# A change to a kernel

A Trainium2 kernel in raw Bass for eight cores. Each change is traced through the code before it is run; then its result is given, and at the end why.

## The inputs

From the reference program:

~~~python
D_MODEL = 1024
BATCH = 8
SEQ = 2048
DEPTH = 1
DEC_BATCH = 128
DEC_SEQ = 8
PAST_LEN = 16384
PAGE_SIZE = 128
CHUNK = 128
SGU_GROUPS = 4
SGU_WIDTH = D_MODEL // 2
SGU_GROUP_DIM = SGU_WIDTH // SGU_GROUPS
POOL_WINDOWS = (2, 4, 8, 16)
POOL_GROUPS = len(POOL_WINDOWS)
POOL_WIDTH = D_MODEL // 4
POOL_GROUP_DIM = POOL_WIDTH // POOL_GROUPS
POOL_STATE = max(POOL_WINDOWS) - 1
N_MEM = 256
X_HEADS = 4
X_WIDTH = D_MODEL // 4
X_HEAD_DIM = X_WIDTH // X_HEADS
N_BRANCH = 3
D_FF = 4 * D_MODEL
D_IN = 2 * SGU_WIDTH + POOL_WIDTH + X_WIDTH + N_BRANCH * D_MODEL
EPS = 1e-6
kernel_name = "hybrid_gmlp_pool_memxattn_decode_step"
def setup_inputs(seed: int = 0) -> dict:
    key = jax.random.key(seed)
    ks = iter(jax.random.split(key, 32))
    nrm = lambda shape, scale=1.0: jax.random.normal(next(ks), shape, jnp.float32) * scale
    gain = lambda shape: 1.0 + 0.05 * jax.random.normal(next(ks), shape, jnp.float32)
    L = DEPTH
    return {
        "x_prompt": nrm((BATCH, SEQ, D_MODEL)),
        "x_sample": nrm((DEC_BATCH, DEC_SEQ, D_MODEL)),
        "mem_prompt": nrm((BATCH, N_MEM, D_MODEL)),
        "cache_mem_k": nrm((L, DEC_BATCH, N_MEM, X_HEADS, X_HEAD_DIM)),
        "cache_mem_v": nrm((L, DEC_BATCH, N_MEM, X_HEADS, X_HEAD_DIM)),
        "state_pool": nrm((L, DEC_BATCH, POOL_STATE, POOL_WIDTH)),
        "g_mix": gain((L, D_MODEL)),
        "w_in": nrm((L, D_MODEL, D_IN), D_MODEL ** -0.5),
        "g_v": gain((L, SGU_WIDTH)),
        "b_v": nrm((L, SGU_WIDTH), 0.02),
        "w_s": nrm((L, SGU_GROUPS, CHUNK, CHUNK), CHUNK ** -0.5),
        "b_s": gain((L, SGU_GROUPS, CHUNK)),
        "w_pool": nrm((L, POOL_GROUPS, POOL_GROUP_DIM, POOL_GROUP_DIM), POOL_GROUP_DIM ** -0.5),
        "pool_scale": 1.0 + 0.1 * nrm((L, POOL_WIDTH)),
        "g_mem": gain((L, D_MODEL)),
        "w_kv": nrm((L, D_MODEL, 2 * X_WIDTH), D_MODEL ** -0.5),
        "w_out_a": nrm((L, SGU_WIDTH, D_MODEL), SGU_WIDTH ** -0.5),
        "w_out_b": nrm((L, POOL_WIDTH, D_MODEL), POOL_WIDTH ** -0.5),
        "w_out_c": nrm((L, X_WIDTH, D_MODEL), X_WIDTH ** -0.5),
        "w_o": nrm((L, D_MODEL, D_MODEL), D_MODEL ** -0.5),
        "g_ffn": gain((L, D_MODEL)),
        "w_up": nrm((L, D_MODEL, D_FF), D_MODEL ** -0.5),
        "w_down": nrm((L, D_FF, D_MODEL), D_FF ** -0.5),
        "g_final": gain((D_MODEL,)),
    }
~~~

## The kernel

This version passes the check below. Parts that the changes do not touch are left out, as marked.

~~~python
import contextlib
import numpy as np
import ml_dtypes
import concourse.bass as bass
import concourse.mybir as mybir
from concourse.bass_utils import run_bass_kernel_spmd
F32 = mybir.dt.float32
BF16 = mybir.dt.bfloat16
AF = mybir.ActivationFunctionType
ALU = mybir.AluOpType
EPS = 1e-6
NT = 17
TOK = 2176
SPLITS = [(0, 436), (436, 872), (872, 1308), (1308, 1744), (1744, 2176)]
C_MASK, C_GV, C_PS, C_END = 0, 128, 132, 134
B_ID, B_CUR, B_PREV, B_FST, B_SC, B_SS, B_END = 0, 128, 640, 704, 832, 1344, 2368
class Marks:
# ... lines 18 to 20 left out
    def sem(self, kind):
        if kind not in self.sems:
            self.sems[kind] = self.stack.enter_context(self.nc.semaphore(kind))
        return self.sems[kind]
    def up(self, instruction, kind, *key, by=1):
        self.level[kind] = self.level.get(kind, 0) + by
        self.steps[(kind,) + key] = self.level[kind]
        instruction.then_inc(self.sem(kind), by)
    def dma(self, instruction, kind, *key):
        self.up(instruction, kind, *key, by=16)
    def at(self, kind, *key):
        return self.sem(kind), self.known.get((kind,) + key, 1)
def write_program(known):
# ... lines 34 to 46 left out
    wpb = din("wpb", [128, 256])
    cst = din("cst", [128, C_END])
    cb = din("cb", [128, B_END], BF16)
# ... lines 50 to 58 left out
    with stack, nc.allow_non_contiguous_dma(reason="small strided rows"), \
            nc.allow_low_precision(reason="bf16 matmul operands, fp32 accumulate"):
        marks = Marks(nc, stack, known)
        up, at, dma = marks.up, marks.at, marks.dma
# ... lines 63 to 75 left out
        xst = [Xlo[:, i * 1024:(i + 1) * 1024] for i in range(4)]
        xlo16 = Xlo[:, 4096:8192].bitcast(BF16)
        xnA = [xlo16[:, i * 1024:(i + 1) * 1024] for i in range(4)]
# ... lines 79 to 90 left out
        memx = kvs[0].bitcast(F32)
        bvb = kvs[1][:, 1024:2048].bitcast(F32)
        wpf = kvs[1][:, 3072:3584].bitcast(F32)
# ... lines 94 to 100 left out
        cstt = sb("cstt", [128, C_END], F32)
        maskT = cstt[:, C_MASK:C_MASK + 128]
        gvcol = cstt[:, C_GV:C_GV + 4]
        pscol = cstt[:, C_PS:C_PS + 2]
        bnd = sb("bnd", [128, B_SC + 64], BF16)
        ones = bnd[:, B_SC:B_SC + 64]
        identb = bnd[:, B_ID:B_ID + 128]
# ... lines 108 to 110 left out
        gb = sb("gb", [128, 1024], F32)
# ... lines 112 to 126 left out
        def xrow(t):
            return x[t * 128:(t + 1) * 128, :]
        def col(i, n=1):
            return stats[:, i:i + n]
        def s_sq(i, n=1):
            return col(i, n)
        def s_rs(i, n=1):
            return col(19 + i, n)
        def s_bn(t):
            return col(38 + 6 * t, 6)
        lnv = col(140, 34).rearrange("p (t a) -> p t a", a=2)
        def s_lr(t, n=1):
            return col(174 + t, n)
        S_R2, S_SM, S_FN = 191, 208, 216
        NORMS = {t: (t, 1) for t in range(8)}
        NORMS.update({t: (t - t % 2, 2) for t in range(8, 16)})
        NORMS.update({16: (16, 1), 17: (17, 2), 18: (17, 2)})
        def hcols(j):
# ... lines 145 to 152 stand in the diff
            CH["mrg%d" % m] = 4 + m
        for n in range(2):
            CH["wo%d" % n] = 12 + n
        for g in range(4):
            for i in range(2):
                CH["up%d_%d" % (g, i)] = 14 + 4 * g + i
                CH["dn%d_%d" % (g, i)] = 16 + 4 * g + i
        slot_of = {"v": 0, "pq": 1, "u": 2, "kv": 3, "mrg0": 3}
        seq = ["mrg%d" % m for m in range(1, 8)] + ["wo0", "wo1"]
        for g in range(4):
            seq += ["up%d_0" % g, "up%d_1" % g, "dn%d_0" % g, "dn%d_1" % g]
        for i, nm in enumerate(seq):
            slot_of[nm] = i % 4
        def w_mark(nm, half=0):
            return "w%d%s" % (slot_of[nm], "ab"[half]), nm
        def W(nm):
            return slots[slot_of[nm]][:, :].rearrange("p (k c) -> p k c", k=8)
        def mrg_gate(m, k, br):
            return slots[slot_of["mrg%d" % m]][:, (k * 3 + br) * 128:(k * 3 + br + 1) * 128]
        def mrg_out(m, k):
            return slots[slot_of["mrg%d" % m]][:, 3072 + k * 128:3200 + k * 128]
        MERGE = [(m, si) for si in range(2) for m in range(3)]
# ... lines 175 to 180 stand in the diff
            return "q_act" if j < 2 else "q"
        def vh_of(j):
            return apre[:, :, 1536:2048] if j == 1 else vh
        def probs_of(j):
            return probs2 if j >= 2 else probs
        def rd_of(j, hp):
            return ([fA[6], fE][hp][:]) if j < 2 else xst[1 + hp][:, 0:512]
        def samp_of(g):
            return xst[3 - 3 * (g % 2)]
        def samp16(g):
            return samp_of(g)[:, :].bitcast(BF16)
        def tm_of(j, g):
# ... lines 193 to 202 left out
        def tensor_program(pe):
# ... lines 204 to 231 left out
            def T(t):
                b = take(("tr", t), (HT_BY[t], t))
                pe.wait_ge(*at("xn", t))
                up(transposed(b, xnA[t % 4]), "mm_tr", t)
            def TM(i):
                b = take(("tr", 17 + i), ("hmT", i))
                pe.wait_ge(*at("xn", 17 + i))
                up(transposed(b, kvs[1][:, i * 2048:i * 2048 + 1024]), "mm_tr", 17 + i)
            def V(t, parts=(0, 1)):
                w = W("v")
                if 0 in parts:
                    b = take(("v", t), ("gv", t))
                    if t < 8:
                        pe.wait_ge(*at(HT_BY[t], t))
                    if t == 0:
                        pe.wait_ge(*at(*w_mark("v", 0)))
                if 1 in parts and t == 0:
                    pe.wait_ge(*at(*w_mark("v", 1)))
                b = place[("v", t)]
                ins = chain(b[:, :], lambda k: hT[:, k, t * 128:(t + 1) * 128], lambda k: w[:, k, :], 8, 4 * parts[0], 4 * parts[-1] + 4)
                if 1 in parts:
                    up(ins, "mm_v", t)
            def P(t, parts=(0, 1)):
                w = W("pq")
                if 0 in parts:
                    take(("p", t), ("pout", t) if t >= 15 else ("plo", t))
                    if t == 0:
                        pe.wait_ge(*at(*w_mark("pq", 0)))
                    if 8 <= t < 16:
                        pe.wait_ge(*at(HT_BY[t], t))
                if 1 in parts and t == 0:
                    pe.wait_ge(*at(*w_mark("pq", 1)))
# ... lines 264 to 267 left out
            def Q(j, parts=(0, 1)):
                w = W("pq")
                c0, c1 = hcols(j)
                if j == 4:
                    pe.wait_ge(*at(HT_BY[16], 16))
                for ft in range(2):
                    if 0 in parts:
                        take(("q", j, ft), (q_by(j), j, ft))
                    b = place[("q", j, ft)]
                    ins = chain(b[:, 0:c1 - c0], lambda k: w[:, k, 256 + ft * 128:256 + (ft + 1) * 128], lambda k: hT[:, k, c0:c1],
                                8, 4 * parts[0], 4 * parts[-1] + 4)
                    if 1 in parts:
                        up(ins, "mm_q", j, ft)
            def bc(tab, o, n, g):
                return tab[:, o + g * n:o + (g + 1) * n]
            def WIN(j):
                c0, c1 = hcols(j)
                pe.wait_ge(*at("plo", btiles(j)[-1]))
                if j == 0:
                    pe.wait_ge(*at("d_bnd"))
                if j == 4:
                    pe.wait_ge(*at("sth"))
                    pe.wait_ge(*at("d_bnds"))
                for ft in range(2):
                    b = take(("win", j, ft), ("pm", j, ft))
                    for t in btiles(j):
                        pr = prs if t == 16 else prt[t % 5]
                        o = 0 if j == 4 else (t % 4) * 128
                        if j == 4:
                            jobs = [(o, [(pr[:, hl * 256:hl * 256 + 256], lambda g: bc(bnds, 0, 128, g)) for hl in range(2)] +
                                     [(sth[0:120, c, hl, :], lambda g, c=c: bnds[0:120, 512 + c * 512 + g * 128:640 + c * 512 + g * 128])
                                      for c in range(2) for hl in range(2)])]
                        elif t == 0:
                            f0 = lambda g: bnd[:, B_FST + g * 32:B_FST + g * 32 + 16]
                            f1 = lambda g: bnd[:, B_FST + g * 32 + 16:B_FST + g * 32 + 32]
                            jobs = [(0, [(pr[:, 0:256], f0), (pr[:, 0:256], f1), (pr[:, 256:512], f0)]),
                                    (16, [(pr[:, hl * 256:hl * 256 + 256], lambda g: bc(bnd, B_CUR, 128, g)[:, 16:128]) for hl in range(2)])]
                        else:
                            pp = prt[(t - 1) % 5]
                            jobs = [(o, [(pr[:, hl * 256:hl * 256 + 256], lambda g: bc(bnd, B_CUR, 128, g)) for hl in range(2)] +
                                     [(pp[:, hl * 256:hl * 256 + 256], lambda g: bnd[:, B_PREV + g * 16:B_PREV + g * 16 + 16]) for hl in range(2)])]
# ... lines 309 to 315 left out
            def U(j, g, parts=(0, 1)):
                w = W("u")
                c0, c1 = hcols(j)
                if 0 in parts:
                    take(("u", j, g), ("ug", j, g))
                    if j == 0 and g == 0:
                        pe.wait_ge(*at(*w_mark("u", 0)))
                if 1 in parts and j == 0 and g == 0:
                    pe.wait_ge(*at(*w_mark("u", 1)))
                b = place[("u", j, g)]
                ins = chain(b[:, 0:c1 - c0], lambda k: w[:, k, g * 128:(g + 1) * 128], lambda k: hT[:, k, c0:c1], 8, 4 * parts[0], 4 * parts[-1] + 4)
                if 1 in parts:
                    up(ins, "mm_u", j, g)
# ... lines 329 to 357 left out
            def S(j, hp):
                c0, c1 = hcols(j)
                if j == 0:
                    pe.wait_ge(*at("kT"))
                pe.wait_ge(*at(q_by(j), j, hp))
                for mc in range(2):
                    for hh in range(2):
                        b = take(("s", j, hp, mc, hh), ("pr", j, hp, mc, hh))
                        up(mm(b[:, :], kT_p[hh * 64:(hh + 1) * 64, hp, mc * 128:(mc + 1) * 128], oT[hh * 64:(hh + 1) * 64, hp, c0:c1], True, True),
                           "mm_s", j, hp, mc, hh)
# ... lines 368 to 494 left out
            T(0)
            warm(3)
            V(0, (0,))
            T(1)
            V(1, (0,))
            T(2)
            V(0, (1,))
            V(1, (1,))
            T(3)
            V(2)
            T(4)
            V(3)
            T(5)
            V(4)
            T(6)
            V(5)
            T(7)
# ... lines 512 to 522 left out
            U(0, 0)
            U(0, 1)
            MIX(0, 0)
            U(0, 2)
            MIX(0, 1)
            T(8)
            U(0, 3)
            MIX(0, 2)
            U(1, 0)
            MIX(0, 3)
            T(9)
            U(1, 1)
            MIX(1, 0)
            U(1, 2)
            MIX(1, 1)
            T(10)
            U(1, 3)
            MIX(1, 2)
            T(11)
            MIX(1, 3)
            P(8)
            P(9)
            P(10)
            P(11)
            Q(2)
            TM(0)
            V(8)
            TM(1)
            V(9)
            V(10)
            KV()
            V(11)
# ... lines 555 to 574 stand in the diff
            Q(3)
            AV(1, 0)
            AV(1, 1)
            V(12)
            V(13)
            T(16)
            V(14)
            V(15)
            Q(4)
            P(16)
            V(16)
# ... lines 586 to 588 left out
            U(3, 0)
            U(3, 1)
            MIX(3, 0)
            U(3, 2)
            MIX(3, 1)
            U(3, 3)
# ... lines 595 to 599 left out
            S(2, 0)
            B(0, 0)
            G(0, 1)
            S(2, 1)
# ... lines 604 to 613 left out
            S(3, 0)
# ... lines 615 to 617 left out
            S(3, 1)
# ... lines 619 to 661 left out
            for g in range(4):
                for si in range(5):
                    for f in range(8):
                        UPF(g, si, f)
                for t in range(NT):
                    DN(g, t)
        def scalar_program(act):
            def fn(out, in_, func, **kw):
                return act.activation(out=out, in_=in_, func=func, **kw)
            def square(t):
# ... lines 672 to 678 stand in the diff
                    act.wait_ge(*at("const", "qbd"))
                up(fn(kvs[1][:, i * 2048:i * 2048 + 1024], memx[:, i * 1024:(i + 1) * 1024], AF.Square, accum_out=s_sq(17 + i)), "sumsq", 17 + i)
            def T(t):
                b = place[("tr", t)]
                act.wait_ge(*at("mm_tr", t))
                up(fn(hT[:, :, t * 128:(t + 1) * 128], b[:, :].bitcast(BF16).rearrange("p (k c) -> p k c", k=8), AF.Identity), "hT_act", t)
            def TM(i):
                b = place[("tr", 17 + i)]
                act.wait_ge(*at("mm_tr", 17 + i))
                up(fn(hmT[:, :, i * 128:(i + 1) * 128], b[:, :].bitcast(BF16).rearrange("p (k c) -> p k c", k=8), AF.Identity), "hmT", i)
            def V(t):
                act.wait_ge(*at("mm_v", t))
                if t >= 8 and t < 16:
                    act.wait_ge(*at("vh", t - (8 if t < 12 else 4)))
                if 8 <= t < 16 and t % 4 < 2:
                    act.wait_ge(*at("apre", t // 4 - 1, 2 + t % 4))
                if t == 16:
                    act.wait_ge(*at("o", 1, 1))
                up(fn(gv_of[t][:], place[("v", t)][:, :], AF.Gelu_apprx_tanh), "gv", t)
            def P(t):
# ... lines 699 to 702 left out
                up(fn(pr[:, 0:256], place[("p", t)][:, 0:256], AF.Identity), "phi", t)
            def Q(j):
                c0, c1 = hcols(j)
                for ft in range(2):
                    act.wait_ge(*at("mm_q", j, ft))
                    up(fn(oT[:, ft, c0:c1], place[("q", j, ft)][:, 0:c1 - c0], AF.Identity), "q_act", j, ft)
            def U(j, g):
                c0, c1 = hcols(j)
                act.wait_ge(*at("mm_u", j, g))
                act.wait_ge(*at("apre", j - 1, g) if j else at("vh", 4 + g))
                if j >= 2 and g >= 2:
                    act.wait_ge(*at("o", j - 2, g - 2))
                if j == 3 and g == 3:
                    act.wait_ge(*at("vh", 16))
                up(fn(ug_of[g][:, 0:c1 - c0], place[("u", j, g)][:, 0:c1 - c0], AF.Gelu_apprx_tanh), "ug", j, g)
            def U4():
                act.wait_ge(*at("mm_u4"))
                act.wait_ge(*at("sth"))
                up(fn(fW[2][:], place[("u4",)][:, :], AF.Gelu_apprx_tanh), "ug4")
            def S(j, hp):
                pr = probs_of(j)
                for mc in range(2):
                    for hh in range(2):
                        act.wait_ge(*at("mm_s", j, hp, mc, hh))
                        if (mc, hh) == (0, 0) and j in (1, 3):
                            act.wait_ge(*at("mm_bd", j - 1, hp))
                        up(fn(pr[:, hp * 4 + hh * 2 + mc, :], place[("s", j, hp, mc, hh)][:, :], AF.Exp, scale=0.125), "pr", j, hp, mc, hh)
            def AV(j, hp):
# ... lines 731 to 740 left out
                up(fn(rd, place[("bd", j, hp)][:, :], AF.Ln), "rl", j, hp)
                act.wait_ge(*at("rl", j, hp))
                up(fn(rd, rd, AF.Exp, scale=-1.0), "rd", j, hp)
            def K_cast():
                act.wait_ge(*at("kf", 1))
                up(fn(kT_p[:].rearrange("p h m -> p (h m)"), fW[3][:], AF.Identity), "kT")
            def V_cast(t):
                act.wait_ge(*at("vf", t))
                up(fn(v_p[:, t, :], fW[t][:, 0:256], AF.Identity), "vp", t)
            def SA1(g):
# ... lines 751 to 753 left out
                up(fn(samp16(g)[:, 0:256], place[("sa1", g)][:, 0:256], AF.Exp, scale=0.125, accum_out=col(c)), "sa_e", g)
            def G(m, si):
                c0, c1 = SPLITS[si]
                for br in range(3):
# ... lines 758 to 765 left out
                    up(fn(gates[n % 11][:, 0:c1 - c0], place[("g", m, si, br)][:, 0:c1 - c0], AF.Sigmoid), "sg", m, si, br)
            def UPF(g, si, f):
# ... lines 768 to 774 left out
                    act.wait_ge(*at("hT_dma%d" % (t % 4), "f", t))
                elif n >= 11:
                    g_, s_, f_ = (n - 11) // 40, (n - 11) // 8 % 5, (n - 11) % 8
                    act.wait_ge(*at("sq_pool" if f_ % 2 else "sq_dve", g_, s_, f_))
                up(fn(rl_of(g, si, f)[:, 0:c1 - c0], place[("up", g, si, f)][:, 0:c1 - c0], AF.Relu), "relu", g, si, f)
            dma(act.dma_start(out=grow, in_=gvec[0].unsqueeze(0)), "d_grow")
            dma(act.dma_start(out=identb, in_=cb[:, B_ID:B_ID + 128]), "d_ident")
            act.wait_ge(*at("const", "onef"))
            fn(tiny[:], onef[0:1, 0:8], AF.Square)
            square(0)
# ... lines 785 to 802 stand in the diff
            V(7)
            for t in range(4):
                P(t)
            Q(0)
            square(8)
            for t in range(4, 8):
                P(t)
            Q(1)
            square(9)
            square(10)
            square(11)
            U(0, 0)
            U(0, 1)
            U(0, 2)
            T(8)
            U(0, 3)
            U(1, 0)
            T(9)
            U(1, 1)
            U(1, 2)
            T(10)
            U(1, 3)
            T(11)
# ... lines 826 to 832 left out
            square(12)
            square(13)
            V(8)
            TM(1)
            V(9)
            square(14)
            square(15)
            V(10)
            K_cast()
            V_cast(0)
# ... lines 843 to 856 stand in the diff
            P(15)
            AV(1, 0)
            AV(1, 1)
            V(12)
            V(13)
            T(16)
            V(14)
            V(15)
            P(16)
            V(16)
            U4()
            for g in range(4):
                U(3, g)
            G(0, 0)
            S(2, 0)
            G(0, 1)
            S(2, 1)
# ... lines 874 to 878 left out
            S(3, 0)
            SA1(0)
            G(2, 1)
            S(3, 1)
# ... lines 883 to 899 left out
            for t in range(NT):
# ... lines 901 to 903 left out
                up(fn(jnk, Xt(t), AF.Square, accum_out=col(S_R2 + t)), "r2", t)
# ... lines 905 to 908 left out
            for t in range(NT - 1):
                act.wait_ge(*at("dn", 3, t, 1, 0))
                act.wait_ge(*at("fin_sq", t - 1) if t else at("r2", NT - 1))
                up(fn(jnk, Xt(t), AF.Square, accum_out=col(S_FN + 3 * t)), "fin_sq", t)
            t = NT - 1
            c = S_FN + 3 * t
            for i, (n, p, a, e) in enumerate(((0, 0, 0, 512), (1, 0, 512, 768), (1, 1, 768, 1024))):
# ... lines 916 to 918 left out
                up(fn(jnk[:, a:e], Xt(t)[:, a:e], AF.Square, accum_out=col(c + i)), "fin_sq", t, i)
# ... lines 920 to 922 left out
            up(fn(yt[:, 0:512], yt[:, 0:512], AF.Identity, scale=col(c + 5)), "y_scaled")
            act.wait_ge(*at("y_scaled"))
            dma(act.dma_start(out=y[t * 128:(t + 1) * 128, 0:512], in_=yt[:, 0:512]), "d_y_half")
        def vector_program(dve):
# ... lines 927 to 932 left out
            def stt(out, in0, scalar, in1, op0, op1):
                return dve.scalar_tensor_tensor(out=out, in0=in0, scalar=scalar, in1=in1, op0=op0, op1=op1)
            def copy(out, in_):
                return dve.tensor_copy(out=out, in_=in_)
            def gain_row(n):
                dve.wait_ge(*at("mm_gain", n))
                up(copy(gb[:, n * 512:(n + 1) * 512], place[("gain", n)][:, :]), "gb_row", n)
            def mean(t, n=1):
                dve.wait_ge(*at("sumsq", t + n - 1))
                up(ts(s_sq(t, n), s_sq(t, n), 1.0 / 1024, EPS, ALU.mult, ALU.add), "meansq", t)
            def N(t):
# ... lines 944 to 950 stand in the diff
                    dve.wait_ge(*at("rstd", 17))
                up(stt(kvs[1][:, i * 2048:i * 2048 + 1024], memx[:, i * 1024:(i + 1) * 1024], s_rs(17 + i), gm, ALU.mult, ALU.mult), "xn", 17 + i)
            def T(t):
                dve.wait_ge(*at("mm_tr", t))
                up(copy(hT[:, :, t * 128:(t + 1) * 128], place[("tr", t)][:, :].bitcast(BF16).rearrange("p (k c) -> p k c", k=8)), "hT_dve", t)
            def V(t):
                dve.wait_ge(*at("gv", t))
                up(dve.bn_stats(out=s_bn(t), in_=gv_of[t][:]), "bn", t)
                dve.wait_ge(*at("bn", t))
                up(dve.bn_aggr(out=lnv[:, t, :], in_=s_bn(t)), "bn", t, "aggr")
# ... lines 961 to 963 left out
            def VO(t):
                sc = (lnv[:, t, 0:1], s_lr(t), ALU.subtract, ALU.mult)
# ... lines 966 to 970 left out
                if t >= 15:
                    up(ts(xst[3 if t == 15 else 0][:, 0:512], gv_of[t][:], *sc), "v_out", t)
            def P(t):
# ... lines 974 to 977 left out
                if t >= 15:
                    up(copy(xst[1 if t == 15 else 2][:, 0:256], b[:, 0:256]), "pout", t)
# ... lines 980 to 985 left out
                        ins = copy(oT[:, ft, c0:c1], b[:, 0:c1 - c0])
                    else:
                        for hh in range(2):
                            h = 2 * ft + hh
                            ins = copy(qbd[hh * 64:(hh + 1) * 64, ft, :, h * 8:(h + 1) * 8],
                                       b[hh * 64:(hh + 1) * 64, 0:128].rearrange("p (b l) -> p b l", l=8))
                    up(ins, "q", j, ft)
            def WIN(j):
                c0, c1 = hcols(j)
                for ft in range(2):
                    dve.wait_ge(*at("mm_win", j, ft))
                    up(copy(pm[:, ft, c0:c1], place[("win", j, ft)][:, 0:c1 - c0]), "pm", j, ft)
            def mask(i):
                dve.wait_ge(*at("d_wst%d" % i))
                if i == 0:
                    dve.wait_ge(*at("d_cst"))
                up(tt(wsf[i], wsf[i], maskT.unsqueeze(1).broadcast_to([128, 4, 128]), ALU.mult), "wsm", i)
            def spatial_bias():
                dve.wait_ge(*at("mm_cc"))
                dve.wait_ge(*at("d_bsb"))
                up(tt(CC[:].rearrange("p g i -> p (g i)"), place[("cc",)][:, :], bsb, ALU.add), "cc")
            def MIX(j, g):
                dve.wait_ge(*at("mm_mix", j, g))
                if j == 0 and g == 0:
                    dve.wait_ge(*at("cc"))
                if g >= 2:
                    dve.wait_ge(*at("apre", j, g - 2))
                up(stt(tm_of(j, g)[:].rearrange("p (t i) -> p t i", i=128), place[("mix", j, g)][:, :].rearrange("p (t i) -> p t i", i=128),
                       gvcol[:, g:g + 1], CC[:, g:g + 1, :].broadcast_to([128, 4, 128]), ALU.mult, ALU.add), "tm", j, g)
            def MIX4():
# ... lines 1016 to 1018 left out
                for g in range(4):
                    ins = stt(fW[3][:, g * 128:(g + 1) * 128].rearrange("p (b l) -> p b l", l=8), b[:, g * 128:(g + 1) * 128].rearrange("p (b l) -> p b l", l=8),
                              gvcol[:, g:g + 1], CC[:, g:g + 1, 0:8].broadcast_to([128, 16, 8]), ALU.mult, ALU.add)
                up(ins, "tm4")
            def KV():
                dve.wait_ge(*at("apre", 0, 3))
                for hp in range(2):
                    dve.wait_ge(*at("mm_kv", hp))
                    up(copy(fW[3][:, hp * 256:(hp + 1) * 256], place[("k", hp)][:, 0:256]), "kf", hp)
                for t in range(2):
                    dve.wait_ge(*at("mm_kv", 2 + t))
                    if t == 1:
                        dve.wait_ge(*at("wsT", 1))
                    up(copy(fW[t][:, 0:256], place[("vm", t)][:, 0:256]), "vf", t)
            def pool_weights():
                dve.wait_ge(*at("d_wpf"))
                for ft in range(2):
                    ins = ts(wpbd[:, ft, :], wpf[:, ft * 128:(ft + 1) * 128], pscol[:, ft:ft + 1], None, ALU.mult)
                up(ins, "wpbd")
            def history():
                h2 = hist[0:120, :].rearrange("p (c x) -> p c x", c=2)
                dve.wait_ge(*at("d_hist", 1))
                up(copy(sth[0:120, :, 0, :], h2), "sth_hi")
                dve.wait_ge(*at("sth_hi"))
                up(tt(sth[0:120, :, 1, :], h2, sth[0:120, :, 0, :], ALU.subtract), "sth")
            def AV(j, hp):
                c0, c1 = hcols(j)
                dve.wait_ge(*at("rd", j, hp))
                up(tt(oT[:, hp, c0:c1], place[("bo", j, hp)][:, :], rd_of(j, hp), ALU.mult), "o", j, hp)
            def WPO(m):
# ... lines 1049 to 1057 left out
            def SA2b(g):
                dve.wait_ge(*at("mm_sa2b", g))
                dve.wait_ge(*at("sa_r", g))
                up(ts(samp16(g)[:, 512:768], place[("sa2b", g)][:, 0:256], col(S_SM + 2 * g + 1), None, ALU.mult), "sa_o", g)
# ... lines 1062 to 1070 left out
            def B(m, si):
                c0, c1 = SPLITS[si]
                for br in range(3):
# ... lines 1074 to 1076 left out
                    up(tt(sg[:, 0:c1 - c0], place[("b", m, si, br)][:, 0:c1 - c0], sg[:, 0:c1 - c0], ALU.mult), "mul", m, si, br)
            def WO(t):
# ... lines 1079 to 1090 left out
                up(tt(fA[t % 4][:].bitcast(BF16)[:, 512:1024], Xt(t)[:, 512:1024], gb[:, 512:1024], ALU.mult), "xg_dve", t)
            def UPF(g, si, f):
# ... lines 1093 to 1095 left out
                up(tt(CR[:, f, c0:c1], rl[:, 0:c1 - c0], rl[:, 0:c1 - c0], ALU.mult), "sq_dve", g, si, f)
            def DN(g, t, n, p=0, a=0, e=512):
                xs = Xt(t)[:, n * 512 + a:n * 512 + e]
                dve.wait_ge(*at("mm_dn", g, t, n, p))
                up(stt(xs, place[("dn", g, t, n, p)][:, 0:e - a], col(S_R2 + t), xs, ALU.mult, ALU.add), "dn", g, t, n, p)
            def F2(t):
                c = S_FN + 3 * t
                dve.wait_ge(*at("fin_sq", t))
                up(ts(col(c + 1), col(c), 1.0 / 1024, EPS, ALU.mult, ALU.add), "fin_ms", t)
            def F3(t, a=0, e=1024):
# ... lines 1106 to 1111 left out
                up(stt(yts[t % 8][:, a:e], Xt(t)[:, a:e], col(S_FN + 3 * t + 2), gb[:, a:e], ALU.mult, ALU.mult), "y_out", t, e)
            up(dve.memset(onef[:], 1.0), "const", "onef")
            up(dve.memset(nhalf[:], -0.5), "const", "nhalf")
            up(dve.memset(qbd, 0.0), "const", "qbd")
            up(dve.memset(ones, 1.0), "const", "ones")
            gain_row(0)
            mean(0)
            gain_row(1)
            N(0)
            mean(1)
            N(1)
# ... lines 1123 to 1153 stand in the diff
                P(t)
            V(7)
            mean(8, 2)
            VF(4, 4)
            WIN(1)
            for t in range(4, 8):
                VO(t)
            spatial_bias()
            N(8)
            MIX(0, 0)
            N(9)
            mean(10, 2)
            MIX(0, 1)
            N(10)
            MIX(0, 2)
            N(11)
# ... lines 1170 to 1173 left out
            mean(17, 2)
# ... lines 1175 to 1181 left out
            mean(12, 2)
            mask(1)
            V(9)
            N(12)
            mean(14, 2)
            V(10)
            KV()
            V(11)
            T(12)
            N(13)
            VF(8, 4)
# ... lines 1193 to 1205 stand in the diff
            P(13)
            P(14)
            mean(16)
            P(15)
            Q(3)
            N(16)
            AV(1, 0)
            AV(1, 1)
            history()
            V(12)
# ... lines 1216 to 1277 left out
            up(ts(r2, r2, 1.0 / 1024, EPS, ALU.mult, ALU.add), "r2_inv", 0)
# ... lines 1279 to 1308 left out
            up(ts(col(c + 4), col(c + 2), col(c + 3), 1.0 / 1024, ALU.add, ALU.mult), "fin_part", 1)
            F3(t - 1, 512, 1024)
            dve.wait_ge(*at("fin_rs", t))
            up(stt(yts[t % 8][:, 512:1024], Xt(t)[:, 512:1024], col(c + 5), gb[:, 512:1024], ALU.mult, ALU.mult), "y_last")
        def gpsimd_program(pool):
            def tt(out, in0, in1, op):
                return pool.tensor_tensor(out=out, in0=in0, in1=in1, op=op)
            def load(nm, *after):
                if after:
                    pool.wait_ge(*at(*after))
                dma(pool.dma_start(out=slots[slot_of[nm]][:, :], in_=wpk[CH[nm]]), *w_mark(nm))
# ... lines 1320 to 1328 stand in the diff
                pool.wait_ge(*at("meansq", t))
                up(tt(s_rs(t, n), s_sq(t, n), nhalf[:, 0:n], ALU.pow), "rstd", t)
            def VF(t, n):
                pool.wait_ge(*at("lnv", t))
                up(tt(s_lr(t, n), lnv[:, t:t + n, 1], nhalf[:, 0:n], ALU.pow), "lnr", t)
            def mask(i):
                pool.wait_ge(*at("wsm", i))
                up(pool.tensor_copy(out=wsT[i], in_=wsf[i]), "wsT", i)
            def MIX(j, g):
                c0, c1 = hcols(j)
                pool.wait_ge(*at("ug", j, g))
                pool.wait_ge(*at("tm", j, g))
                up(tt(apre[:, g, c0:c1], tm_of(j, g)[:], ug_of[g][:], ALU.mult), "apre", j, g)
            def MIX4():
                pool.wait_ge(*at("ug4"))
                pool.wait_ge(*at("tm4"))
                up(tt(apre[:, :, 2048:2176], fW[3][:].rearrange("p (g i) -> p g i", g=4), fW[2][:].rearrange("p (g i) -> p g i", g=4), ALU.mult), "apre4")
            def load_kv(g):
                i = g % 2
                if g == 0:
                    pool.wait_ge(*at("xn", 18))
# ... lines 1350 to 1354 left out
                dma(pool.dma_start(out=kvs[i][:, 0:2048], in_=ck[g]), "d_k%d" % i, g)
                dma(pool.dma_start(out=kvs[i][:, 2048:4096], in_=cv[g]), "d_v%d" % i, g)
            def chunk_out(t):
                g2 = xst[3 if t == 15 else 0][:, 0:512]
                pool.wait_ge(*at("v_out", t))
                up(tt(g2, g2, gb[:, 0:512], ALU.mult), "v_gain", t)
                pool.wait_ge(*at("v_gain", t))
                up(tt(g2, g2, gb[:, 512:1024], ALU.add), "v_rows", t)
# ... lines 1363 to 1371 left out
            def WO(t):
# ... lines 1373 to 1377 left out
                up(tt(fA[t % 4][:].bitcast(BF16)[:, 0:512], Xt(t)[:, 0:512], gb[:, 0:512], ALU.mult), "xg_pool", t)
            def UPF(g, si, f):
                c0, c1 = SPLITS[si]
                rl = rl_of(g, si, f)
                pool.wait_ge(*at("relu", g, si, f))
                up(tt(CR[:, f, c0:c1], rl[:, 0:c1 - c0], rl[:, 0:c1 - c0], ALU.mult), "sq_pool", g, si, f)
            def F2(t):
                c = S_FN + 3 * t
                pool.wait_ge(*at("fin_ms", t))
                up(tt(col(c + 2), col(c + 1), nhalf[:, 0:1], ALU.pow), "fin_rs", t)
# ... lines 1388 to 1410 stand in the diff
            VF(4, 4)
            load("kv")
            MIX(0, 0)
            MIX(0, 1)
            rstd(10, 2)
            MIX(0, 2)
            MIX(0, 3)
            for g in range(4):
                MIX(1, g)
            rstd(17, 2)
# ... lines 1421 to 1467 left out
            for t in range(NT - 1):
                F2(t)
            t = NT - 1
            pool.wait_ge(*at("dn", 3, t, 0, 0))
            pool.wait_ge(*at("d_gb", "final"))
            pool.wait_ge(*at("d_y%d" % (t % 8), t - 8))
            up(tt(yts[t % 8][:, 0:512], Xt(t)[:, 0:512], gb[:, 0:512], ALU.mult), "y_half")
            c = S_FN + 3 * t
            pool.wait_ge(*at("fin_part", 1))
            up(tt(col(c + 5), col(c + 4), nhalf[:, 0:1], ALU.pow), "fin_rs", t)
# ... lines 1478 to 1484 stand in the diff
            def TD(t):
                sp.wait_ge(*at("xn", t))
                dma(sp.dma_start_transpose(out=hT[:, :, t * 128:(t + 1) * 128], in_=xnA[t % 4]), "hT_dma%d" % (t % 4), t)
            def load_X(t):
                dma(sp.dma_start(out=Xt(t), in_=xrow(t)), "X_in%d" % (t % 8), t)
            for t in range(2):
                load_row(t)
            sp.wait_ge(*at(*w_mark("pq", 0)))
            dma(sp.dma_start(out=bnd[:, B_CUR:B_SC], in_=cb[:, B_CUR:B_SC]), "d_bnd")
            dma(sp.dma_start(out=cstt[:], in_=cst), "d_cst")
            load_wst(0)
            dma(sp.dma_start(out=bvb, in_=gbv[512:1024].partition_broadcast(128)), "d_bvb")
            dma(sp.dma_start(out=bsb, in_=bsx.partition_broadcast(128)), "d_bsb")
            for t in range(8, 12):
                load_row(t)
            sp.wait_ge(*at("x_in3", 11))
            dma(sp.dma_start(out=gm, in_=gvec[1].partition_broadcast(128)), "d_gm")
            for i in range(2):
                dma(sp.dma_start(out=memx[:, i * 1024:(i + 1) * 1024], in_=mem[i * 128:(i + 1) * 128, :]), "d_mem", i)
            load_wst(1)
            dma(sp.dma_start(out=wpf, in_=wpb), "d_wpf")
            dma(sp.dma_start(out=bnds, in_=cb[:, B_SC:B_END]), "d_bnds")
            sp.wait_ge(*at("apre", 0, 2))
            for c in range(2):
                dma(sp.dma_start(out=hist[0:120, c * 256:(c + 1) * 256], in_=spst[c * 8:(c + 1) * 8].rearrange("b r c -> (b r) c")), "d_hist", c)
            dma(sp.dma_start(out=pool_s[:, 0:7, :], in_=spst[:, 8:15, :]), "d_pool_old")
            for t in range(12, 16):
                load_row(t)
            sp.wait_ge(*at("kf", 1))
            dma(sp.dma_start(out=mkT, in_=fW[3][:]), "d_kv_out", 0)
            for t in range(2):
                sp.wait_ge(*at("vf", t))
                dma(sp.dma_start(out=mv[t * 128:(t + 1) * 128, :], in_=fW[t][:, 0:256]), "d_kv_out", 1 + t)
            for t in (13, 14, 15):
                TD(t)
            load_row(16)
            sp.wait_ge(*at("pout", 15))
            dma(sp.dma_start(out=pool_p, in_=xst[1][113:128, 0:256]), "d_pool_p")
            sp.wait_ge(*at("xn", 16))
            dma(sp.dma_start(out=gb[:], in_=gbv.partition_broadcast(128)), "d_gb", "v")
            sp.wait_ge(*at("pout", 16))
            dma(sp.dma_start(out=pool_s[:, 7:15, :], in_=xst[2][:, 0:256]), "d_pool_s")
            for o, t in enumerate((15, 16)):
                sp.wait_ge(*at("v_rows", t))
                dma(sp.dma_start(out=cvo[o * 128:(o + 1) * 128, :], in_=xst[3 if t == 15 else 0][:, 0:512]), "d_cvo%d" % o)
            dma(sp.dma_start(out=gb[:], in_=gvec[2].partition_broadcast(128)), "d_gb", "ffn")
# ... lines 1531 to 1539 left out
            for t in range(NT):
                sp.wait_ge(*at("xg_pool", t))
                sp.wait_ge(*at("xg_dve", t))
                dma(sp.dma_start_transpose(out=hT[:, :, t * 128:(t + 1) * 128], in_=fA[t % 4][:].bitcast(BF16)), "hT_dma%d" % (t % 4), "f", t)
            dma(sp.dma_start(out=gb[:], in_=gvec[3].partition_broadcast(128)), "d_gb", "final")
            for t in range(NT - 1):
                sp.wait_ge(*at("y_out", t, 1024))
                dma(sp.dma_start(out=y[t * 128:(t + 1) * 128, :], in_=yts[t % 8]), "d_y%d" % (t % 8), t)
            t = NT - 1
            sp.wait_ge(*at("y_last"))
            dma(sp.dma_start(out=y[t * 128:(t + 1) * 128, 512:1024], in_=yts[t % 8][:, 512:1024]), "d_y_last")
# ... lines 1551 to 1578 left out
def kernel(x_prompt, x_sample, mem_prompt, cache_mem_k, cache_mem_v, state_pool,
# ... lines 1580 to 1610 left out
    wpb = np.zeros((128, 2, 128), np.float32)
    for g in range(4):
        o = (g % 2) * 64
        wpb[o:o + 64, g // 2, o:o + 64] = wp[g].T
    cst = np.zeros((128, C_END), np.float32)
    cst[:, C_MASK:C_MASK + 128] = np.triu(np.ones((128, 128)))
    cst[:, C_GV:C_GV + 4] = A(g_v)[0].reshape(4, 128).T
    cst[:, C_PS:C_PS + 2] = A(pool_scale)[0].reshape(2, 128).T
# ... lines 1619 to 1622 left out
    for g, w_ in enumerate((2, 4, 8, 16)):
        inw = (d_ >= 0) & (d_ < w_)
        cbf[:, B_CUR + g * 128:B_CUR + (g + 1) * 128] = inw / w_ - np.eye(128)
# ... lines 1626 to 1632 left out
        cbf[:, B_SC + g * 128:B_SC + (g + 1) * 128] = (inw & same) / w_ - np.eye(128)
# ... lines 1634 to 1640 left out
    shared = {"wpk": wpk, "wst": f(wst.reshape(128, 1024)), "bsx": f(bs.reshape(512)), "wpb": f(wpb.reshape(128, 256)),
              "cst": cst, "cb": cbf, "gvec": f(gvec), "gbv": f(gbv)}
    xp, xs, mem = A(x_prompt), A(x_sample), A(mem_prompt)
    ckk, cvv, sp = A(cache_mem_k)[0], A(cache_mem_v)[0], A(state_pool)[0]
# ... lines 1645 to 1667 left out
~~~

## The check

Each version is built for the chip and then run in the instruction-level simulator with its race detector on. The run must end, and the outputs must be finite and agree with the reference within bounds. A version can fail by a data race, a semaphore race, a deadlock, NaN or inf, wrong values, a read of memory that it has not written, or a refusal by the build. The simulator fills memory that was never written with NaN and refuses most reads of bytes that still belong to an earlier tile.

## Change 1, to the kernel above

~~~diff
--- before.py
+++ after.py
@@ -145,8 +145,8 @@
             return (2048, 2176) if j == 4 else (j * 512, (j + 1) * 512)
         def btiles(j):
             return [16] if j == 4 else [4 * j + i for i in range(4)]
-        HT_BY = {t: "hT_act" for t in (0, 2, 4, 6, 8, 9, 10, 11, 16)}
-        HT_BY.update({t: "hT_dve" for t in (1, 3, 5, 7, 12)})
+        HT_BY = {t: "hT_act" for t in (0, 3, 8, 9, 10, 11, 16)}
+        HT_BY.update({t: "hT_dve" for t in (1, 2, 4, 5, 6, 7, 12)})
         HT_BY.update({t: "hT_dma%d" % (t % 4) for t in (13, 14, 15)})
         CH = {"v": 0, "pq": 1, "u": 2, "kv": 3}
         for m in range(8):
@@ -175,6 +175,8 @@
         MERGE = [(0, 0), (0, 1), (1, 0), (1, 1), (2, 0), (2, 1)] + [(m, si) for si in range(2, 5) for m in range(3)] + \
                 [(m, si) for m in range(3, 8) for si in range(5)]
         GATE_NO = {ms: 3 * i for i, ms in enumerate(MERGE)}
+        def xst_of(t):
+            return memx[:, (t - 4) * 1024:(t - 3) * 1024] if t in (4, 5) else xst[t - 6 if t in (6, 7) else t % 4]
         def x_by(t):
             return "%s%d" % ("x_pool" if 2 <= t < 8 else "x_in", t % 4)
         def q_by(j):
@@ -555,20 +557,20 @@
             T(12)
             S(0, 0)
             WIN(2)
+            U(2, 0)
             S(0, 1)
-            U(2, 0)
+            U(2, 1)
             AV(0, 0)
             AV(0, 1)
-            U(2, 1)
+            U(2, 2)
             MIX(2, 0)
-            U(2, 2)
+            U(2, 3)
             MIX(2, 1)
-            U(2, 3)
             MIX(2, 2)
             MIX(2, 3)
             P(12)
+            S(1, 0)
             P(13)
-            S(1, 0)
             P(14)
             S(1, 1)
             P(15)
@@ -672,7 +674,7 @@
                 act.wait_ge(*at(x_by(t), t))
                 if t >= 4:
                     act.wait_ge(*at("mm_tr", t - 4))
-                up(fn(xnA[t % 4], xst[t % 4], AF.Square, accum_out=s_sq(t)), "sumsq", t)
+                up(fn(xnA[t % 4], xst_of(t), AF.Square, accum_out=s_sq(t)), "sumsq", t)
             def square_mem(i):
                 if i == 0:
                     act.wait_ge(*at("d_mem", 1))
@@ -785,18 +787,16 @@
             square(1)
             T(0)
             square(2)
-            T(2)
             square(3)
             square(4)
             V(0)
             V(1)
             square(5)
-            T(4)
+            T(3)
+            square(6)
             V(2)
-            square(6)
+            square(7)
             V(3)
-            square(7)
-            T(6)
             V(4)
             V(5)
             V(6)
@@ -843,14 +843,16 @@
             V_cast(1)
             V(11)
             S(0, 0)
+            U(2, 0)
             S(0, 1)
+            U(2, 1)
             AV(0, 0)
             AV(0, 1)
-            for g in range(4):
-                U(2, g)
+            U(2, 2)
+            U(2, 3)
             P(12)
+            S(1, 0)
             P(13)
-            S(1, 0)
             P(14)
             S(1, 1)
             square(16)
@@ -944,7 +946,7 @@
                 if t == 0:
                     dve.wait_ge(*at("gb_row", 1))
                 dve.wait_ge(*at("rstd", NORMS[t][0]))
-                up(stt(xnA[t % 4], xst[t % 4], s_rs(t), gb[:], ALU.mult, ALU.mult), "xn", t)
+                up(stt(xnA[t % 4], xst_of(t), s_rs(t), gb[:], ALU.mult, ALU.mult), "xn", t)
             def NM(i):
                 if i == 0:
                     dve.wait_ge(*at("d_gm"))
@@ -1123,31 +1125,33 @@
             T(1)
             mean(2)
             N(2)
+            T(2)
             mean(3)
             N(3)
             mean(4)
-            T(3)
             N(4)
             mean(5)
             N(5)
+            T(4)
+            mean(6)
+            N(6)
             T(5)
-            mean(6)
+            mean(7)
+            N(7)
+            T(6)
             V(0)
-            N(6)
-            mean(7)
             V(1)
-            N(7)
+            T(7)
             V(2)
-            T(7)
             V(3)
-            V(4)
-            V(5)
             VF(0, 4)
             for t in range(4):
                 P(t)
             for t in range(4):
                 VO(t)
             mask(0)
+            V(4)
+            V(5)
             V(6)
             WIN(0)
             for t in range(4, 8):
@@ -1193,13 +1197,13 @@
             WIN(2)
             for t in range(8, 12):
                 VO(t)
+            N(14)
             AV(0, 0)
             AV(0, 1)
-            pool_weights()
-            N(14)
+            N(15)
             MIX(2, 0)
             MIX(2, 1)
-            N(15)
+            pool_weights()
             MIX(2, 2)
             MIX(2, 3)
             P(12)
@@ -1320,9 +1324,9 @@
             def load_half(nm, a):
                 dma(pool.dma_start(out=slots[slot_of[nm]][:, a * 2048:(a + 1) * 2048], in_=wpk[CH[nm]][:, a * 2048:(a + 1) * 2048]), *w_mark(nm, a))
             def load_row(t):
-                if t >= 4:
-                    pool.wait_ge(*at("xn", t - 4))
-                dma(pool.dma_start(out=xst[t % 4], in_=xrow(t)), x_by(t), t)
+                if t in (6, 7):
+                    pool.wait_ge(*at("xn", t - 6))
+                dma(pool.dma_start(out=xst_of(t), in_=xrow(t)), x_by(t), t)
             def rstd(t, n=1):
                 if t == 0:
                     pool.wait_ge(*at("const", "nhalf"))
@@ -1388,23 +1392,22 @@
             load_half("v", 0)
             load_row(2)
             load_half("v", 1)
-            load_row(3)
+            for t in (3, 4, 5):
+                load_row(t)
             rstd(0)
-            load_row(4)
+            load_row(6)
             rstd(1)
-            load_row(5)
+            load_row(7)
+            load_half("pq", 0)
             rstd(2)
-            load_row(6)
+            load_half("pq", 1)
             rstd(3)
             rstd(4)
-            load_row(7)
-            load_half("pq", 0)
+            load_half("u", 0)
             rstd(5)
-            load_half("pq", 1)
+            load_half("u", 1)
             rstd(6)
-            load_half("u", 0)
             rstd(7)
-            load_half("u", 1)
             VF(0, 4)
             mask(0)
             rstd(8, 2)
@@ -1478,7 +1481,7 @@
         def sync_program(sp):
             def load_row(t):
                 if t >= 4:
-                    sp.wait_ge(*at("xn", t - 4))
+                    sp.wait_ge(*at("xn", t - 2 if t in (8, 9) else t - 4))
                 dma(sp.dma_start(out=xst[t % 4], in_=xrow(t)), x_by(t), t)
             def load_wst(i):
                 dma(sp.dma_start(out=wsf[i], in_=wst[:, i * 512:(i + 1) * 512].rearrange("p (g i) -> p g i", g=4)), "d_wst%d" % i)
~~~

### Trace

1. Hunks in order.
   - HT_BY: t=2, 4, 6 move from hT_act to hT_dve, and t=3 moves from hT_dve to hT_act.
   - `xst_of`: t=4, 5 go to the two halves of memx (kvs[0]), t=6, 7 to xst[0], xst[1], the others to xst[t % 4].
   - PE: U(2,g) and S(1,0) move among S, AV, MIX, P.
   - ACT `square`: reads `xst_of(t)`.
   - ACT start: T(2), T(4), T(6) go, T(3) comes, squares 6 and 7 move up. ACT middle: U(2,g) and S(1,0) move as on PE.
   - DVE `N`: reads `xst_of(t)`. DVE start: T and N are reordered, V(4), V(5) move after VO. DVE middle: N(14), N(15) move up, pool_weights moves down.
   - Pool `load_row`: the wait on xn t-4 is kept only as xn t-6 for t=6, 7. Pool start: rows 3, 4, 5 load at once, and 6, 7 after rstd(0), rstd(1).
   - SP `load_row`: rows 8, 9 wait on xn t-2.

2. Shapes of `xst_of`. memx is kvs[0] viewed as F32. `memx[:, i * 1024:(i + 1) * 1024]` with i=0, 1 is already used by square_mem, so t=4 gives columns 0:1024 and t=5 gives 1024:2048. Both are [128, 1024] F32, like an xst slot. Loader, `square` and `N` all name the same function for t=2..7. SP keeps `xst[t % 4]`, which agrees with `xst_of` for t=0, 1 and t>=8. Addresses agree.

3. Is memx overwritten too early by the mem rows? SP does `sp.wait_ge(*at("x_in3", 11))` before the d_mem loads. Row 11 is issued after xn 7. On DVE, N(7) follows N(4) and N(5), and each N's `rstd` wait stands behind sumsq of the same row through meansq. The reads of rows 4 and 5 are done by then; the chain does not depend on DVE issue order alone, since Pool's rows 6 and 7 and T(4), T(5) lie between: DVE T(5) waits mm_tr 5, and PE's T(5) waits xn 5. Closed. Other names laid over kvs[0] would stand in left-out lines.

4. Slot reuse in xst. Row 6 goes into xst[0] after xn 0, and row 7 into xst[1] after xn 1; N(0) follows square(0) through sumsq, meansq and rstd, so both readers are done. Row 8 goes into xst[0] after xn 6, row 9 into xst[1] after xn 7. Row 10 goes into xst[2], last held by row 2, after xn 6; row 11 into xst[3], last held by row 3, after xn 7. DVE's T(2) waits mm_tr 2, which follows xn 2, and ACT's T(3) similarly serves row 3; N(6) is behind square(6), which follows T(3) on ACT. The data addresses are safe.

5. Semaphores of those loads. `x_by` is unchanged: `"x_pool" if 2 <= t < 8`, with t % 4. So row 2 and row 6 share x_pool2, row 3 and row 7 share x_pool3, while row 4 has x_pool0 and row 5 x_pool1 alone. Each DMA adds 16: row 2 is marked at 16, row 6 at 32; row 3 at 16, row 7 at 32. `square(2)` waits x_pool2 >= 16, `square(3)` waits x_pool3 >= 16.

6. Before the change, row 6 was issued behind `pool.wait_ge(*at("xn", t - 4))`, that is xn 2, which follows square(2), which had already consumed x_pool2 >= 16. Only then could the second increment begin. Is there an order left after the change? Pool now runs load_row(2), load_half("v", 1), rows 3, 4, 5, rstd(0), load_row(6) behind xn 0, rstd(1), load_row(7) behind xn 1. xn 0 descends from row 0 on SP (x_in0), square(0), mean(0), rstd(0) and the gain rows. Nothing in it waits for x_pool2. xn 1 descends from row 1 and DVE's N(1); it waits for neither x_pool2 nor x_pool3. The intervening rstd calls wait meansq 0 and 1 only.

7. Does the common Pool queue order the two? The Trainium skill's DMA page says that DMAs on one queue are not ordered in completion, that sixteen engines finish independently, each posting +1, and that with two DMAs in flight on one semaphore a wait can pass before the earlier one has landed because the later one's early increments fill the count. It asks for one semaphore per in-flight slot. Example: row 2 has 14 of 16 increments, row 6 gives two early ones, x_pool2 reads 16, and square(2) reads xst[2] with bytes missing.

8. Is it a shared semaphore that is harmless, as d_hist and d_mem are? There the wait names the last mark only (`at("d_hist", 1)`, `at("d_mem", 1)`), which needs all the increments. Here the wait at 16 is an intermediate one, and ACT may reach square(2) after row 6 has been issued: ACT does square(1), T(0), square(2), with T(0) waiting on mm_tr 0, itself behind xn 0, the very mark that frees row 6. So the overlap is realistic. The suspicion does not close.

9. Row 8 on x_in0 and row 9 on x_in1: the earlier increments, rows 0 and 1, were consumed by square(0) and square(1) before xn 6 and xn 7. Those are ordered.

10. Start-up progress. PE runs V(0) first half, T(1), V(1) first half, T(2), V(0), V(1), T(3), V(2), T(4) and so on. V(2) needs hT_dve 2, made by DVE T(2) after mm_tr 2. V(3) needs hT_act 3, made by ACT T(3), behind V(0), V(1) and square(5), which needs mm_tr 1. DVE T(4) needs mm_tr 4, behind V(2). N(6) needs square(6), behind ACT T(3) and mm_tr 2. DVE T(6) needs PE V(4), which needs hT_dve 4. No cycle shows; the `take` bank table is in left-out lines.

11. Middle reorder. ACT U(2,2) waits o(0,0), made by DVE AV(0,0) behind N(14). N(14) needs square(14), which ACT issued earlier, and U(2,2) comes after ACT AV(0,*). PE issues AV(0,*) before U(2,2). U(2,0), U(2,1) wait only apre 1,g. N(15) needs square(15), earlier on ACT. pool_weights needs only d_wpf; its buffer's later overwriter, in load_kv, waits in left-out lines 1350 to 1354. No fault is shown.

12. Ranking. The data slots are kept apart by new waits, but the row 2/row 6 and row 3/row 7 pairs now have two unordered DMAs on x_pool2 and x_pool3 with a wait at the intermediate value 16. This lies at the very start of the run and exists on every schedule, because no wait orders it. Any stale read of xst[2] or xst[3] is only a consequence. The forecast is a semaphore race.

Verdict before the run: it fails with a semaphore race (chance of passing: 6 in 100).

### Result

The version failed with a semaphore race.

~~~text
SemaphoreRace: Activation (I-6293) waits for semaphore $192 x_pool2 >= 16, which can be met by Pool (I-9005) (incremented it to 16) and also by Pool (I-9014) (incremented it to 32): on hardware the wait may pass after either.
~~~

## Trying a fix

Steps 5 to 8 found this fault: I-6293 is the wait in square(2), I-9005 the load of row 2 and I-9014 that of row 6 on `x_pool2`. Rows 3 and 7 repeat it on `x_pool3`. Each later load must follow `sumsq` of row t - 4.

~~~diff
--- before.py
+++ after.py
@@ -1327,4 +1327,5 @@
                 if t in (6, 7):
                     pool.wait_ge(*at("xn", t - 6))
+                    pool.wait_ge(*at("sumsq", t - 4))
                 dma(pool.dma_start(out=xst_of(t), in_=xrow(t)), x_by(t), t)
             def rstd(t, n=1):
~~~

`sumsq` 2 and 3 come from squares issued behind the waits for 16, so rows 6 and 7 now increment after those waits. The `xn` waits still guard xst[0] and xst[1]. Squares 2 and 3 need only rows already loaded and T(0), whose rstd(0) precedes both Pool waits, so no cycle appears. No semaphore is added. A fault in unprinted aliases of memx or in the middle reorder could still have been hidden. Chance of passing: 86 in 100.

The patched version passed the check.

The run confirms that the added waits clear the reported race and deadlock nothing; it was not on a chip. The patch cures the fault for both row pairs, at the price of a new order: rows 6 and 7, and Pool's later work, now wait for squares 2 and 3. "must follow" is too strong: separate semaphores would also do, and so would a Pool wait for the earlier row's 16 increments before the later load. "need only rows already loaded" is false: the rows are only issued, and ACT's wait on `const` also precedes. The guess about unprinted aliases and the middle reorder showed no fault.

## Why change 1 failed

The deciding rule is the one on the Trainium skill's DMA page: with two DMAs in flight on one semaphore, the later one's early increments can fill the count. Before the change, the wait on xn t - 4 protected these lines, since each such mark follows the square that waits at the lower count. A chip could read `xst[2]` before row 2 has fully landed.

The trace in hindsight. Steps 5 to 7 decided it. Step 8 rightly set this apart from `d_mem` and `d_hist`.

Step 3 is false in saying that Pool's rows 6 and 7 lie between N(5) and N(7): in the failing version Pool issues both loads behind xn 0 and xn 1, before `rstd(4)`, and so before N(4) can run. The order it needs still holds through T(4) and T(5) on DVE.

Step 6 is false in "wait meansq 0 and 1 only": `rstd(0)` also waits `pool.wait_ge(*at("const", "nhalf"))`, which does not order row 6 either.

Step 11 is false in "U(2,0), U(2,1) wait only apre 1,g": ACT's `U` also waits `act.wait_ge(*at("mm_u", j, g))`.

Step 12's second pair, rows 3 and 7, follows from the code and was not named by the message. The patched version orders both pairs together, so its run does not test the second one alone.

Steps 3, 10 and 11 left doubts on left-out lines (the kvs[0] views, the bank table, `load_kv`). The failing run did not settle them; the patched version keeps those parts of the change and passed the check.

To carry over. When a prefetch is moved ahead of the wait that freed its slot, check not only that the buffer is free but also that, for every wait at a lower count of the load's semaphore, the new load is issued after that wait has been met or after all the increments that it counts have arrived. A semaphore of its own for the new load also avoids the race.
